# A change to a kernel

A Trainium2 kernel in Tile. Each change is traced through the code before it is run; then its result is given, and at the end why.

## The inputs

From the reference program:

~~~python
D_MODEL = 2048
BATCH = 1
SEQ = 256
DEPTH = 1
CHUNK = 64
Q_BLOCK = 128
ROPE_THETA = 10000.0
EPS = 1e-6
DA_HEADS = 8
DA_HEAD_DIM = 128
DA_V_DIM = 2 * DA_HEAD_DIM
DA_QK_WIDTH = DA_HEADS * 2 * DA_HEAD_DIM
DA_WIDTH = DA_HEADS * DA_V_DIM
RW_HEAD_DIM = 64
RW_HEADS = D_MODEL // RW_HEAD_DIM
RW_WIDTH = RW_HEADS * RW_HEAD_DIM
RW_DECAY_RANK = max(32, int(round(math.sqrt(D_MODEL) * 1.8 / 32)) * 32)
RW_AAA_RANK = max(32, int(round(math.sqrt(D_MODEL) * 1.8 / 32)) * 32)
RW_GATE_RANK = max(32, int(round(0.6 * D_MODEL ** 0.8 / 32)) * 32)
RW_GN_EPS = 1e-5 * RW_HEAD_DIM
RW_TOTAL = 3 * RW_WIDTH + RW_DECAY_RANK + RW_AAA_RANK + RW_GATE_RANK
D_FF = -(-8 * D_MODEL // (3 * 256)) * 256
OFF_DA_Q = 0
OFF_DA_K = OFF_DA_Q + DA_QK_WIDTH
OFF_DA_V = OFF_DA_K + DA_QK_WIDTH
OFF_RW = OFF_DA_V + DA_WIDTH
OFF_GATE = OFF_RW + RW_TOTAL
N_IN = OFF_GATE + 2 * D_MODEL
kernel_name = "hybrid_diffattn_rwkv7_gated_block"
_drawn_inputs = setup_inputs
def setup_inputs(seed: int = 0) -> dict:
    key = jax.random.key(seed)
    ks = jax.random.split(key, 28)
    L = DEPTH
    def nrm(k, shape, scale):
        return jax.random.normal(k, shape, jnp.float32) * scale
    return {
        "x": nrm(ks[0], (BATCH, SEQ, D_MODEL), 1.0),
        "w_in": nrm(ks[1], (L, D_MODEL, N_IN), D_MODEL ** -0.5),
        "b_gate": nrm(ks[2], (L, 2 * D_MODEL), 0.01),
        "g_mix_pre": 1.0 + nrm(ks[3], (L, D_MODEL), 0.05),
        "g_mix_post": 1.0 + nrm(ks[4], (L, D_MODEL), 0.05),
        "g_ffn_pre": 1.0 + nrm(ks[5], (L, D_MODEL), 0.05),
        "g_ffn_post": 1.0 + nrm(ks[6], (L, D_MODEL), 0.05),
        "da_lambda_q": nrm(ks[7], (L, 2, DA_HEAD_DIM), 0.1),
        "da_lambda_k": nrm(ks[8], (L, 2, DA_HEAD_DIM), 0.1),
        "da_subln_g": 1.0 + nrm(ks[9], (L, DA_V_DIM), 0.05),
        "rw_mu": jax.random.uniform(ks[10], (L, RW_TOTAL), jnp.float32),
        "rw_w0": jax.random.uniform(ks[11], (L, RW_WIDTH), jnp.float32, minval=-6.0, maxval=0.0),
        "rw_w_up": nrm(ks[12], (L, RW_DECAY_RANK, RW_WIDTH), 0.5 * RW_DECAY_RANK ** -0.5),
        "rw_a0": nrm(ks[13], (L, RW_WIDTH), 0.1),
        "rw_a_up": nrm(ks[14], (L, RW_AAA_RANK, RW_WIDTH), 0.5 * RW_AAA_RANK ** -0.5),
        "rw_g_up": nrm(ks[15], (L, RW_GATE_RANK, RW_WIDTH), RW_GATE_RANK ** -0.5),
        "rw_k_k": 0.85 + nrm(ks[16], (L, RW_WIDTH), 0.05),
        "rw_k_a": 1.0 + nrm(ks[17], (L, RW_WIDTH), 0.05),
        "rw_r_k": nrm(ks[18], (L, RW_HEADS, RW_HEAD_DIM), 0.1),
        "rw_ln_w": 1.0 + nrm(ks[19], (L, RW_WIDTH), 0.05),
        "rw_ln_b": nrm(ks[20], (L, RW_WIDTH), 0.01),
        "w_branch_a": nrm(ks[21], (L, DA_WIDTH, D_MODEL), DA_WIDTH ** -0.5),
        "w_branch_b": nrm(ks[22], (L, RW_WIDTH, D_MODEL), RW_WIDTH ** -0.5),
        "w_out": nrm(ks[23], (L, D_MODEL, D_MODEL), D_MODEL ** -0.5),
        "w_ffn_in": nrm(ks[24], (L, D_MODEL, 2 * D_FF), D_MODEL ** -0.5),
        "w_ffn_out": nrm(ks[25], (L, D_FF, D_MODEL), D_FF ** -0.5),
    }
def setup_inputs(seed=0):
    import zlib
    import numpy as np
    out = dict(_drawn_inputs(seed))
    spreads = {}
    factors = {'b_gate': 8.0, 'rw_w_up': 4.958, 'rw_a0': 2.768, 'rw_k_k': 3.264, 'rw_ln_b': 8.0}
    for name, (base, spread) in spreads.items():
        noise = np.random.default_rng([zlib.crc32(name.encode()), seed]).standard_normal(out[name].shape)
        drawn = base * np.exp(spread * noise) if base else spread * noise
        out[name] = __import__('jax').numpy.asarray(drawn.astype(out[name].dtype))
    for name, factor in factors.items():
        out[name] = (out[name] * factor).astype(out[name].dtype)
    return out
~~~

## The kernel

This version passes the check below. Parts that the changes do not touch are left out, as marked.

~~~python
import math
from contextlib import ExitStack
import numpy as np
import concourse.bass as bass
import concourse.tile as tile
from concourse import mybir
from concourse._compat import with_exitstack
F32 = mybir.dt.float32
F32R = mybir.dt.float32r
I32 = mybir.dt.int32
AF = mybir.ActivationFunctionType
ALU = mybir.AluOpType
AX = mybir.AxisListType
SGL = 5
WARM0 = 80
WARM1 = 20
WB = 2
YB = 2
GD = 4
STAG = 1.6
ORDER = [0, 1, 100, 2, 3, 101, 4, 5, 102, 6, 7, 103, 8, 9, 104, 10, 11, 105, 12, 13, 14, 15, 106, 107]
PINV, PCH = 0, -10000
P = 128
D = 2048
T = 256
NK = D // P
DFF = 5632
NF = DFF // P
NH = 8
NG = 16
CH = 64
NC = T // CH
KAPPA = math.exp(-0.5)
SCALE = 1.0 / math.sqrt(128.0)
LAMBDA_INIT = 0.8 - 0.6 * math.exp(0.0)
VS = {mybir.EngineType.DVE, mybir.EngineType.Activation}
NEG = float(np.finfo(np.float32).min)
RW_GN_EPS = 1e-5 * 64
EPS = 1e-6
BKC, UVC, ARC, SW = 256, 384, 512, 640
IW = 512
_VEC = [("mu_r", 16), ("mu_k", 16), ("mu_v", 16), ("mu_l", 4), ("w0", 16), ("a0", 16), ("k_k", 16),
        ("k_a", 16), ("r_k", 16), ("ln_w", 16), ("ln_b", 16), ("b_gate", 32), ("g_mix", 16),
        ("g_ffn", 16), ("subln", 2), ("lq", 2), ("lk", 2)]
VOFF, NV = {}, 0
# ... lines 46 to 48 left out
class Stack:
    def __init__(self, first, second, n):
        self.first, self.second, self.n = first, second, n
    def __getitem__(self, key):
        i = key[1]
        t, i = (self.first, i) if i < self.n else (self.second, i - self.n)
        return t[(key[0], i) + tuple(key[2:])]
@with_exitstack
def hybrid_block(ctx: ExitStack, tc: tile.TileContext, io):
    nc = tc.nc
    pool = ctx.enter_context
    const = pool(tc.tile_pool(name="const", bufs=1))
    ring = pool(tc.tile_pool(name="ring", bufs=3))
    dram = pool(tc.tile_pool(name="dram", bufs=1, space=bass.MemoryType.DRAM))
    psum = pool(tc.tile_pool(name="psum", bufs=2, space=bass.MemoryType.PSUM))
    def bank(tag):
        return psum.tile([P, 512], F32, tag=tag, name=tag, bufs={"acc": 3, "mm": 3, "tr": 2}[tag])
    hctx = ExitStack()
    const2 = hctx.enter_context(tc.tile_pool(name="const2", bufs=1, side="right", reuse_waits="tile"))
    cst = const2.tile([P, 4 * P + 3 * T + 2], F32, tag="cst", name="cst")
    bones = cst[:, 0:128]
    ones = cst[:, 128:256]
    gmask = cst[:, 256:384]
    cmat = cst[:, 384:512]
    cosT = cst[:, 512:768]
    sinT = cst[:, 768:1024]
    smask = cst[:, 1024:1280]
    hsel = cst[:, 1280:1282]
    ident = const.tile([P, P], F32, tag="ident", name="ident")
    vec = const.tile([P, NV], F32, tag="vec", name="vec")
    def v(name, i=0, n=1):
        return vec[:, VOFF[name] + i:VOFF[name] + i + n]
    mhalf = const.tile([P, 8], F32, tag="mhalf", name="mhalf")
    nc.gpsimd.memset(mhalf, -0.5)
    warm = const.tile([P, P], mybir.dt.bfloat16, tag="warm", name="warm")
    nc.vector.memset(warm, 1.0)
    def keep_warm(n):
        out = bank("acc")
        for _ in range(n):
            mm = nc.tensor.matmul(out[:, 0:P], lhsT=warm, rhs=warm, start=True, stop=True)
        return mm
    def unit_parts(src):
        raw = ring.tile([P, 1024], F32, tag="raw", name="raw", bufs=4)
        nc.sync.dma_start(out=raw, in_=src)
        hi = ring.tile([P, 1024], F32R, tag="hi", name="hi", bufs=4)
        lo = ring.tile([P, 1024], F32R, tag="lo", name="lo", bufs=4)
        return (hi, lo, lambda: nc.scalar.activation(hi, raw, AF.Copy),
                lambda: nc.vector.tensor_tensor(out=lo, in0=raw, in1=hi.bitcast(F32), op=ALU.subtract))
    def unit(src):
        hi, lo, fill_hi, fill_lo = unit_parts(src)
        with tc.high_priority(offset=3000):
            fill_hi()
            fill_lo()
        return hi, lo
    def step_t(out, hi, lo, kk, xT, k, nk):
        nc.tensor.matmul(out, lhsT=hi[:, kk * P:(kk + 1) * P], rhs=xT[:, k, :], start=(k == 0), stop=False)
        nc.tensor.matmul(out[:, 0:T], lhsT=lo[:, kk * P:(kk + 1) * P], rhs=xT[:, k, 0:T], start=False, stop=(k == nk - 1))
    def total(out):
        t = ring.tile([P, T], F32, tag="sum", name="sum", bufs=4)
        nc.scalar.copy(t, out[:, T:2 * T])
        nc.vector.tensor_tensor(out=t, in0=out[:, 0:T], in1=t, op=ALU.add)
        return t
    def project_t(src, base, xT, nk, tag="acc"):
        out = bank(tag)
        for u in range(nk // 8):
            hi, lo = unit(src[base * (nk // 8) + u])
            for kk in range(8):
                step_t(out, hi, lo, kk, xT, u * 8 + kk, nk)
        return total(out)
    def project_many(src, bases, xT, nk, first=None):
        outs = [bank("acc") for _ in bases]
        for u in range(nk // 8):
            ws = []
            for b in bases:
                ws.append(first.pop(0) if first else unit(src[b * (nk // 8) + u]))
            for kk in range(8):
                for out, (hi, lo) in zip(outs, ws):
                    step_t(out, hi, lo, kk, xT, u * 8 + kk, nk)
        return [total(out) for out in outs]
    def project_rows(outs, src, base, xT, nk, width, banks_shared=False, tail=0):
        per = 1024 // width
        n = nk // per
        def part(u, j, hi, lo):
            for kk in range(per):
                k = u * per + kk
                wh, wl = hi[:, kk * width:(kk + 1) * width], lo[:, kk * width:(kk + 1) * width]
                for jj in j:
                    xh = xT[:, k, jj * P:(jj + 1) * P]
                    xl = xT[:, k, T + jj * P:T + (jj + 1) * P]
                    for i, (x, w) in enumerate(((xh, wh), (xh, wl), (xl, wh))):
                        first = k == 0 and i == 0 and (jj == 0 or not banks_shared)
                        mm = nc.tensor.matmul(outs[jj], lhsT=x, rhs=w, start=first,
                                              stop=(k == nk - 1 and i == 2 and (jj == 1 or not banks_shared)))
            return mm
        held = []
        for u in range(n):
            hi, lo = unit(src[base + u])
            if u < n - tail:
                part(u, (0, 1), hi, lo)
            else:
                held.append((u, hi, lo))
        if tail:
            for u, hi, lo in held:
                mm = part(u, (0,), hi, lo)
            with tc.issue_after(mm.ins):
                for u, hi, lo in held:
                    part(u, (1,), hi, lo)
    def split(dst, src, scale=1.0):
        nc.scalar.activation(dst[:, 0:T], src, AF.Copy, scale=scale)
        nc.vector.scalar_tensor_tensor(out=dst[:, T:2 * T], in0=src, scalar=scale, in1=dst[:, 0:T].bitcast(F32),
                                       op0=ALU.mult, op1=ALU.subtract)
    def product(out, w, parts):
        terms = [t for i, x in parts for t in ((i, x[:, 0:T]), (i, x[:, T:2 * T]), (T + i, x[:, 0:T]))]
        for n, (i, x) in enumerate(terms):
            nc.tensor.matmul(out, lhsT=w[:, i:i + P], rhs=x, start=(n == 0), stop=(n == len(terms) - 1))
    def at(priority):
        return tc.high_priority(offset=tc.cur_priority - priority)
    def rsqrt_heads(small, sq, scale, add, floor, out, n=2):
        sp = bank("mm")
        for j in range(n):
            nc.tensor.matmul(sp[:, 2 * j:2 * j + 2], lhsT=sq[:, j * P:(j + 1) * P], rhs=hsel, start=True, stop=True)
        r = small.tile([P, 2 * n], F32, tag="rs_r", name="rs_r", bufs=2)
        if floor is None:
            nc.vector.tensor_scalar(out=r, in0=sp[:, 0:2 * n], scalar1=scale, scalar2=add, op0=ALU.mult, op1=ALU.add)
        else:
            nc.vector.tensor_scalar(out=r, in0=sp[:, 0:2 * n], scalar1=floor, scalar2=None, op0=ALU.max)
        q = small.tile([P, 2 * n], F32, tag="rs_q", name="rs_q", bufs=2)
        nc.gpsimd.tensor_tensor(out=q, in0=r, in1=mhalf[:, 0:2 * n], op=ALU.pow)
        e = small.tile([P, 2 * n, 64], F32, tag="rs_e", name="rs_e", bufs=4 // n)
        nc.scalar.copy(e, q[:, :, None].to_broadcast([P, 2 * n, 64]))
        for j in range(n):
            nc.tensor.transpose(out=out[:, j * P:(j + 1) * P], in_=e[:, 2 * j:2 * j + 2, :], identity=ident)
    def rstd_of(small, ss, n, eps, width=1):
        r = small.tile([P, width], F32, tag="rstd", name="rstd", bufs=2)
        nc.vector.tensor_scalar(out=r, in0=ss, scalar1=1.0 / n, scalar2=eps, op0=ALU.mult, op1=ALU.add)
        q = small.tile([P, width], F32, tag="rstdq", name="rstdq", bufs=2)
        nc.gpsimd.tensor_tensor(out=q, in0=r, in1=mhalf[:, 0:width], op=ALU.pow)
        return q
    def rstd_sum(small, parts, tag):
        ss = small.tile([P, 1], F32, tag=tag, name=tag, bufs=2)
        nc.vector.tensor_reduce(out=ss, in_=parts, axis=AX.X, op=ALU.add)
        return rstd_of(small, ss, D, EPS)
    class Norm:
        def __init__(self, work, x2, parts, xT, gain):
            self.work, self.x2, self.parts, self.xT, self.gain, self.q = work, x2, parts, xT, gain, {}
            self.xn = work.tile([P, 2, D], F32, tag="xn", name="xn")
        def rstd(self, j):
            self.q[j] = rstd_sum(self.work, self.parts[:, j], "ss")
        def scaled(self, j, i, engine):
            cs = slice(i * T, (i + 1) * T)
            if engine is nc.scalar:
                nc.scalar.activation(self.xn[:, j, cs], self.x2[:, j, cs], AF.Copy, scale=self.q[j])
            else:
                engine.tensor_scalar(out=self.xn[:, j, cs], in0=self.x2[:, j, cs], scalar1=self.q[j], scalar2=None, op0=ALU.mult)
        def out(self, i):
            for k in (2 * i, 2 * i + 1):
                tp = bank("tr" if k % 5 in (1, 3) else "mm")[:, 0:T]
                for j in range(2):
                    nc.tensor.transpose(out=tp[:, j * P:(j + 1) * P], in_=self.xn[:, j, k * P:(k + 1) * P], identity=ident)
                split(self.xT[:, k], tp, scale=v(self.gain, k))
        def finish(self, extra):
            self.scaled(1, 0, nc.vector)
            self.scaled(1, 1, nc.scalar)
            self.scaled(1, 2, nc.vector)
            for i in range(-1, 8):
                if i >= 0:
                    self.out(i)
                for f in extra.get(i, ()):
                    f()
                if 0 <= i and i + 3 < 8:
                    self.scaled(1, i + 3, nc.vector if i % 2 else nc.scalar)
    def post_norm_add(work, src, xT, nk, y, x2, gain, done, between=None, tail=None):
        gb = work.tile([P, D], F32, tag="gb", name="gb")
        nc.scalar.dma_start(out=gb, in_=gain)
        ssl = work.tile([P, 2, 4], F32, tag="ssl", name="ssl")
        slabs = [slice(sl * 512, (sl + 1) * 512) for sl in range(4)]
        def squares(acc, sl, j):
            nc.scalar.activation(y[:, j, slabs[sl]], acc[j], AF.Square, accum_out=ssl[:, j, sl:sl + 1])
        def gained(acc, sl, j):
            nc.vector.tensor_tensor(out=y[:, j, slabs[sl]], in0=acc[j], in1=gb[:, slabs[sl]], op=ALU.mult)
        def add(sl, j, q):
            cs = slabs[sl]
            nc.vector.scalar_tensor_tensor(out=x2[:, j, cs], in0=y[:, j, cs], scalar=q, in1=x2[:, j, cs], op0=ALU.mult, op1=ALU.add)
        for sl in range(4):
            acc = [bank("acc"), bank("acc")]
            project_rows(acc, src, sl * (nk // 2), xT, nk, 512, tail=3 if sl == 3 else 0)
            if sl < 3:
                for j in range(2):
# ... lines 237 to 240 left out
        pre = work.tile([P, 2], F32, tag="pre", name="pre")
        nc.vector.tensor_reduce(out=pre, in_=ssl[:, :, 0:3], axis=AX.X, op=ALU.add)
        nc.vector.tensor_scalar(out=pre, in0=pre, scalar1=1.0 / D, scalar2=EPS, op0=ALU.mult, op1=ALU.add)
        def rstd(j):
            r = work.tile([P, 1], F32, tag="rstd", name="rstd", bufs=2)
            nc.vector.tensor_scalar(out=r, in0=ssl[:, j, 3:4], scalar1=1.0 / D, scalar2=pre[:, j:j + 1], op0=ALU.mult, op1=ALU.add)
            q = work.tile([P, 1], F32, tag="rstdq", name="rstdq", bufs=2)
            nc.gpsimd.tensor_tensor(out=q, in0=r, in1=mhalf[:, 0:1], op=ALU.pow)
            return q
        with tc.high_priority(offset=4000), tc.manual_schedule(engines=VS):
# ... lines 251 to 267 left out
    img = [dram.tile([NC, P, 2, IW], F32, tag=f"img{p}", name=f"img{p}") for p in range(NG // 2)]
    tb_d = [dram.tile([64, CH, P], F32, tag=f"tb{b}", name=f"tb{b}") for b in range(2)]
    oa_d = dram.tile([P, NK, T], F32, tag="oa_d", name="oa_d")
    bv_d = dram.tile([P, NK, T], F32, tag="bv_d", name="bv_d")
    ob_d = dram.tile([P, NK, T], F32, tag="ob_d", name="ob_d")
    pcs = const2.tile([64, NC - 2, NG, 2], F32, tag="pcs", name="pcs")
    sg = const2.tile([P, 2, 2 * T], F32R, tag="sg", name="sg")
    with tc.tile_pool(name="hpool", bufs=1) as hpool:
        hT = hpool.tile([P, NK, 2 * T], F32R, tag="H", name="hT")
        with tc.tile_pool(name="pre", bufs=1) as pre:
            keep_warm(WARM0)
            x_sb = pre.tile([P, 2, D], F32, tag="x", name="x_sb")
            xsq = pre.tile([P, 512], F32, tag="xsq", name="xsq")
            ssl = pre.tile([P, 2, 4], F32, tag="ssp", name="ssp")
# ... lines 282 to 298 left out
        omu = const2.tile([P, 52], F32, tag="omu", name="omu")
        nc.vector.tensor_scalar(out=omu, in0=vec[:, 0:52], scalar1=-1.0, scalar2=1.0, op0=ALU.mult, op1=ALU.add)
        hb = const2.tile([P, 64], F32, tag="hb", name="hb")
        nc.vector.tensor_scalar(out=hb[:, 0:32], in0=v("w0", 0, 32), scalar1=0.5, scalar2=None, op0=ALU.mult)
        nc.vector.tensor_scalar(out=hb[:, 32:64], in0=v("b_gate", 0, 32), scalar1=0.5, scalar2=None, op0=ALU.mult)
        hka = const2.tile([P, 34], F32, tag="hka", name="hka")
# ... lines 305 to 307 left out
        arena = hpool.tile([P, 8192], F32, tag="X", name="arena")
# ... lines 309 to 311 left out
        def inv_load(b):
            for s in range(0, CH, 16):
                for q in range(2):
                    nc.scalar.dma_start(out=lt[q * 64:(q + 1) * 64, s:s + 16], in_=tb_d[b][:, s:s + 16, 0:CH])
        def inv_step(b, s):
            n, m = s // 2 + 1, CH - 1 - s
            tv = tmi[:, 0:n * m].rearrange("p (j t) -> p j t", j=n)
            nc.vector.tensor_tensor(out=tv, in0=xt[:, 0:n, s:s + 1].to_broadcast([P, n, m]),
                                    in1=lt[:, s:s + 1, s + 1:CH].to_broadcast([P, n, m]), op=ALU.mult)
            nc.vector.tensor_tensor(out=xt[:, 0:n, s + 1:CH], in0=xt[:, 0:n, s + 1:CH], in1=tv, op=ALU.add)
        def inv_begin(b):
            nc.gpsimd.memset(xt, 0.0)
            f = xt.rearrange("p a b -> p (a b)")
            nc.gpsimd.memset(f[0:64, 0::CH + 2], 1.0)
            nc.gpsimd.memset(f[64:128, 1::CH + 2], 1.0)
        def inv_store(b):
            for q in range(2):
                nc.scalar.dma_start(out=tb_d[b][:, q:CH:2, 0:CH], in_=xt[q * 64:(q + 1) * 64])
        with tc.tile_pool(name="att", bufs=2) as w2, tc.tile_pool(name="mix1", bufs=2) as w1:
            def tmp(tag, shape=(P, T), bufs=2):
                return w1.tile(list(shape), F32, tag=tag, name=tag, bufs=bufs)
            def shifted(out, ps, i):
                nc.scalar.activation(out, ps, AF.Copy, scale=omu[:, i:i + 1])
                nc.vector.scalar_tensor_tensor(out=out[:, 1:T], in0=ps[:, 0:T - 1], scalar=vec[:, i:i + 1],
                                               in1=out[:, 1:T], op0=ALU.mult, op1=ALU.add)
            tw = w1.tile([P, 2 * T], F32R, tag="tw", name="tw", bufs=1)
            al = w1.tile([P, 2 * T], F32R, tag="al", name="al", bufs=1)
            accs = project_many(io["w_inb"], [48, 49, 50], hT, NK, [w[0:2] for w in first])
            nc.sync.dma_start(out=cst, in_=io["cst"])
            bonesr = w1.tile([P, P], F32R, tag="bonesr", name="bonesr", bufs=1)
# ... lines 342 to 355 left out
            lam = const.tile([P, 3], F32, tag="lam", name="lam")
# ... lines 357 to 359 left out
            lex = const.tile([P, 2], F32, tag="lex", name="lex")
            nc.scalar.activation(lex, lps[:, 0:2], AF.Exp)
            nc.vector.tensor_tensor(out=lam[:, 2:3], in0=lex[:, 1:2], in1=lex[:, 0:1], op=ALU.subtract)
            nlam = const.tile([P, 1], F32, tag="nlam", name="nlam")
            nc.vector.tensor_scalar(out=nlam, in0=lam[:, 2:3], scalar1=-LAMBDA_INIT, scalar2=None, op0=ALU.add)
            def rwkv_prep(g):
# ... lines 366 to 368 left out
                ups = w1.tile([P, 2 * T], F32R, tag="ups", name="ups", bufs=1)
# ... lines 370 to 414 left out
                rk = w1.tile([P, 2 * T], F32R, tag="rk", name="rk", bufs=1)
                split(rk, km)
                bm = bank("mm")
                for i in range(2):
                    nc.tensor.matmul(bm[:, 0:T], lhsT=bonesr, rhs=rk[:, i * T:(i + 1) * T], start=(i == 0), stop=(i == 1))
                bv = tmp("sq")
                nc.vector.tensor_tensor(out=bv, in0=bm[:, 0:T], in1=vv, op=ALU.mult)
                nc.gpsimd.dma_start(out=bv_d[:, g, :], in_=bv)
                nc.gpsimd.memset(stg[0:64, :, UVC:UVC + P], 0.0)
                tv = bank("tr")
                for c in range(NC):
                    nc.tensor.matmul(tv[64:128, c * P:(c + 1) * P], lhsT=vv[:, c * CH:(c + 1) * CH], rhs=cmat, start=True, stop=True)
                nc.scalar.copy(stg[64:128, :, UVC:UVC + P], tv[64:128].rearrange("p (c t) -> p c t", c=NC))
                gp = [bank("mm"), bank("mm")]
                for h in range(2):
                    for c in range(NC):
                        nc.tensor.matmul(gp[h][:, c * P:(c + 1) * P], lhsT=bk[h * 64:(h + 1) * 64, c, :],
                                         rhs=stg[h * 64:(h + 1) * 64, c, ARC:ARC + 2 * CH], start=True, stop=True)
                for h in range(2):
                    nc.vector.tensor_tensor(out=stg[:, :, h * P:(h + 1) * P], in0=gp[h].rearrange("p (c t) -> p c t", c=NC),
                                            in1=gmask[:, None, :].to_broadcast([P, NC, P]), op=ALU.mult)
                tp = bank("tr")
                for c in range(NC):
                    nc.tensor.transpose(out=tp[:, c * P:(c + 1) * P], in_=bkp[:, c, :], identity=ident)
# ... lines 439 to 441 left out
                for h in range(2):
                    nc.scalar.dma_start(out=tb[2 * (g % 2) + h, :, g % 8 // 2], in_=stg[0:64, :, h * P:(h + 1) * P])
                    nc.sync.dma_start(out=im[0:64, :, h * P:(h + 1) * P], in_=stg[h * 64:(h + 1) * 64, :, ARC:ARC + P])
                nc.gpsimd.dma_start(out=im[64:128, :, 0:2 * P], in_=stg[64:128, :, 0:2 * P])
                nc.gpsimd.dma_start(out=im[:, :, BKC:BKC + 2 * P], in_=stg[:, :, BKC:BKC + 2 * P])
            def attention(h):
                def tmp(tag, shape=(P, T), bufs=2):
                    return w2.tile(list(shape), F32, tag=tag, name=tag, bufs=bufs)
                qk = []
                for i in range(4):
                    acc = project_t(io["w_inb"], 52 + 4 * h + i, hT, NK)
                    m1 = tmp("m1")
                    nc.vector.tensor_tensor(out=m1, in0=acc, in1=cosT, op=ALU.mult)
# ... lines 455 to 457 left out
                    t = tmp(f"qk{i}", bufs=1)
                    nc.gpsimd.tensor_tensor(out=t, in0=m1, in1=m2, op=ALU.add)
                    qk.append(t)
                va = bank("acc")
                project_rows([va[:, 0:256], va[:, 256:512]], io["w_inv"], 4 * h, hT, NK, 256, banks_shared=True)
                vs = tmp("vs", (P, 2, 256))
                nc.scalar.copy(vs, va.rearrange("p (j e) -> p j e", j=2))
                ptp = bank("tr")
                for qt in range(2):
                    nk = P * (qt + 1)
                    sb = bank("mm")
                    s = sb.rearrange("p (c k) -> p c k", c=2)[:, :, 0:nk]
                    for c in range(2):
                        nc.tensor.matmul(s[:, c], lhsT=qk[c][:, qt * P:(qt + 1) * P], rhs=qk[2 + c][:, 0:nk], start=True, stop=True)
                    nc.vector.memset(s[0:64, :, nk - 64:nk], NEG)
                    mx = tmp("mx", (P, 2))
                    nc.vector.tensor_reduce(out=mx, in_=s, axis=AX.X, op=ALU.max)
                    nc.vector.tensor_scalar(out=mx, in0=mx, scalar1=-SCALE, scalar2=None, op0=ALU.mult)
                    pe = tmp("pe", (P, 2, 256))
                    z = tmp("z", (P, 2))
                    for c in range(2):
                        nc.scalar.activation(pe[:, c, 0:nk], s[:, c], AF.Exp, scale=SCALE, bias=mx[:, c:c + 1], accum_out=z[:, c:c + 1])
                    nc.vector.reciprocal(z, z)
                    nc.vector.tensor_tensor(out=z[:, 1:2], in0=z[:, 1:2], in1=nlam, op=ALU.mult)
                    nc.scalar.activation(pe[:, 1, 0:nk], pe[:, 1, 0:nk], AF.Copy, scale=z[:, 1:2])
                    nc.vector.scalar_tensor_tensor(out=pe[:, 0, 0:nk], in0=pe[:, 0, 0:nk], scalar=z[:, 0:1], in1=pe[:, 1, 0:nk],
                                                   op0=ALU.mult, op1=ALU.add)
                    for kt in range(qt + 1):
                        nc.tensor.transpose(out=ptp[:, (qt + kt) * P:(qt + kt + 1) * P], in_=pe[:, 0, kt * P:(kt + 1) * P], identity=ident)
                pT = tmp("pT", (P, 3 * P))
                nc.scalar.copy(pT, ptp[:, 0:3 * P])
                ob = bank("mm")
                nc.tensor.matmul(ob[:, 0:256], lhsT=pT[:, 0:P], rhs=vs[:, 0], start=True, stop=True)
                nc.tensor.matmul(ob[:, 256:512], lhsT=pT[:, P:2 * P], rhs=vs[:, 0], start=True, stop=False)
# ... lines 492 to 497 left out
                for j in range(2):
                    nc.scalar.activation(os_[:, j], ob[:, j * 256:(j + 1) * 256], AF.Copy, scale=q[:, j:j + 1])
                tp = bank("tr")
                for f in range(2):
                    for j in range(2):
                        nc.tensor.transpose(out=tp[:, f * T + j * P:f * T + (j + 1) * P], in_=os_[:, j, f * P:(f + 1) * P], identity=ident)
                oT = tmp("oT", (P, 2, T), bufs=1)
                for f in range(2):
                    nc.scalar.activation(oT[:, f], tp[:, f * T:(f + 1) * T], AF.Copy, scale=hka[:, 32 + f:33 + f])
                nc.gpsimd.dma_start(out=oa_d[:, 2 * h:2 * h + 2, :], in_=oT)
            inv_begin(0)
            steps = list(range(CH - 1))
            p_inv = None
            for item in ORDER:
                if item >= 100:
# ... lines 513 to 517 left out
                if g == 7:
                    inv_load(0)
                for s in [steps.pop(0) for _ in range(min(len(steps), 8))] if g >= 8 else []:
                    inv_step(0, s)
            inv_store(0)
        opool = hctx.enter_context(tc.tile_pool(name="opool", bufs=1, side="right", reuse_waits="tile"))
        gts = opool.tile([P, 32, T], F32, tag="gts", name="gts")
        p_mid = tc.cur_priority
        def reload_split(dst, src, n):
            for k in range(0, n, 4):
                raw = ring.tile([P, 1024], F32, tag="raw", name="raw", bufs=4)
                nc.sync.dma_start(out=raw, in_=src[:, k:k + 4, :])
                for kk in range(4):
                    split(dst[:, k + kk], raw[:, kk * T:(kk + 1) * T])
        with at(p_inv + PINV):
            inv_begin(1)
            inv_load(1)
            for s in range(CH - 1):
                inv_step(1, s)
            inv_store(1)
        for j in range(32):
            acc = project_t(io["w_inb"], 84 + j, hT, NK)
            nc.scalar.activation(gts[:, j], acc, AF.Tanh, scale=0.5, bias=hb[:, 32 + j:33 + j])
        oaT = hpool.tile([P, NK, 2 * T], F32R, tag="X", name="oaT")
        with at(p_mid + 1000):
            reload_split(oaT, oa_d, NK)
        for j in range(NK):
            acc = project_t(io["w_ba"], j, oaT, NK)
            nc.vector.scalar_tensor_tensor(out=gts[:, j], in0=gts[:, j], scalar=1.0, in1=acc, op0=ALU.add, op1=ALU.mult)
        obT = hpool.tile([P, NK, 2 * T], F32R, tag="H", name="obT")
        with tc.tile_pool(name="chain", bufs=2, reuse_waits="tile") as cp:
            def chunk(p, c, ck, tb, y, nxt):
                wk, yb = bank("mm"), bank("tr")
                heads = [(g, h, (2 * g + h) * CH) for g in range(2) for h in range(2)]
                for g, h, o in heads:
                    nc.tensor.matmul(wk[0:64, o:o + CH], lhsT=ck[:, g, h * P:h * P + CH],
                                     rhs=ck[:, g, UVC + h * CH:UVC + (h + 1) * CH], start=True, stop=True)
                w = cp.tile([64, 2 * P], F32, tag="w", name="w", bufs=WB)
                nc.scalar.copy(w, wk[0:64, 0:2 * P])
                for g, h, o in heads:
                    nc.tensor.matmul(yb[h * 64:(h + 1) * 64, g * CH:(g + 1) * CH], lhsT=ck[:, g, UVC + h * CH:UVC + (h + 1) * CH],
                                     rhs=ck[:, g, h * P + CH:(h + 1) * P], start=(g == 0), stop=False)
                state = ck[0:64, :, UVC:UVC + P]
                if 0 < c < NC - 1:
                    st = cp.tile([P, 2 * P], F32, tag="st", name="st", bufs=WB)
                    nc.gpsimd.tensor_tensor(out=st[64:128].rearrange("p (g h e) -> p g h e", g=2, h=2),
                                            in0=state.rearrange("p g (h e) -> p g h e", h=2),
                                            in1=pcs[:, c - 1, 2 * p:2 * p + 2, :, None].to_broadcast([64, 2, 2, CH]), op=ALU.mult)
                for g, h, o in heads:
                    nc.tensor.matmul(wk[0:64, 2 * P + o:2 * P + o + CH], lhsT=tb[:, 2 * g + h, 0:CH], rhs=w[:, o:o + CH], start=True, stop=True)
                nc.vector.tensor_copy(state, wk[0:64, 2 * P:4 * P].rearrange("p (g e) -> p g e", g=2))
                if nxt is not None:
                    for g, h, o in heads:
                        nc.tensor.matmul(wk[64:128, o:o + CH], lhsT=ck[:, g, BKC + h * CH:BKC + (h + 1) * CH],
                                         rhs=ck[:, g, UVC + h * CH:UVC + (h + 1) * CH], start=True, stop=True)
                    new, sp = nxt[0:64, :, UVC:UVC + P], wk[64:128, 0:2 * P].rearrange("p (g e) -> p g e", g=2)
                    if c:
                        nc.vector.tensor_tensor(out=new, in0=sp, in1=st[64:128].rearrange("p (g e) -> p g e", g=2), op=ALU.add)
                    else:
                        nc.vector.tensor_copy(new, sp)
                for g, h, o in heads:
                    nc.tensor.matmul(yb[h * 64:(h + 1) * 64, g * CH:(g + 1) * CH], lhsT=ck[0:64, g, UVC + h * CH:UVC + (h + 1) * CH],
                                     rhs=tb[:, 2 * g + h, CH:P], start=False, stop=(g == 1))
                nc.scalar.copy(y[:, :, c * CH:(c + 1) * CH], yb[:, 0:P].rearrange("p (g t) -> p g t", g=2))
            def finish(p, y):
                def tmp(tag, bufs=1):
                    return cp.tile([P, 2, T], F32, tag=tag, name=tag, bufs=bufs)
                yf = y.rearrange("p g t -> p (g t)")
                sq = tmp("ysq")
                nc.scalar.activation(sq, y, AF.Square)
                up = tmp("upg")
                nc.sync.dma_start(out=up, in_=io["up_g"][2 * p:2 * p + 2].rearrange("g p t -> p g t"))
                bv = tmp("bv")
                nc.sync.dma_start(out=bv, in_=bv_d[:, 2 * p:2 * p + 2, :])
                vp, gate = bank("mm"), bank("mm")
                rsqrt_heads(cp, sq.rearrange("p g t -> p (g t)"), 1.0 / 64, RW_GN_EPS, None, vp, 4)
                nc.vector.tensor_tensor(out=yf, in0=yf, in1=vp, op=ALU.mult)
                for g in range(2):
                    ups = cp.tile([P, 2 * T], F32R, tag="ups", name="ups", bufs=1)
                    split(ups, up[:, g])
                    product(gate[:, g * T:(g + 1) * T], ups, [(0, sg[:, 0]), (P, sg[:, 1])])
                    nc.vector.tensor_scalar(out=y[:, g], in0=y[:, g], scalar1=v("ln_w", 2 * p + g), scalar2=v("ln_b", 2 * p + g),
                                            op0=ALU.mult, op1=ALU.add)
                nc.gpsimd.tensor_tensor(out=y, in0=y, in1=bv, op=ALU.add)
                nc.vector.tensor_tensor(out=yf, in0=yf, in1=gate, op=ALU.mult)
                if p < GD:
                    nc.gpsimd.dma_start(out=ob_d[:, 2 * p:2 * p + 2, :], in_=y)
                else:
                    for g in range(2):
                        split(obT[:, 2 * p + g], y[:, g])
            def chain_load(p, c):
                ck = cp.tile([P, 2, IW], F32, tag="ck", name="ck", bufs=SGL)
                nc.gpsimd.dma_start(out=ck, in_=img[p][c])
                tb = cp.tile([64, 4, P], F32, tag="tb", name="tb", bufs=SGL)
                nc.sync.dma_start(out=tb, in_=tb_d[p // 4].rearrange("(p c h) s t -> p c s h t", c=NC, h=4)[p % 4, c])
                return ck, tb
            with at(p_mid + PCH):
                ys, cks = {}, {}
                for _, p, c in sorted((p * STAG + c, p, c) for p in range(NG // 2) for c in range(NC)):
                    if c == 0:
                        ys[p] = cp.tile([P, 2, T], F32, tag="y", name="y", bufs=YB)
                        cks[p] = chain_load(p, 0)
                    nxt = chain_load(p, c + 1) if c < NC - 1 else None
                    chunk(p, c, *cks[p], ys[p], nxt and nxt[0])
                    cks[p] = nxt
                    if c == NC - 1:
                        finish(p, ys[p])
        mixT = hpool.tile([P, NK, 2 * T], F32R, tag="X", name="mixT")
        with tc.tile_pool(name="mrg", bufs=2) as mp:
            reload_split(obT, ob_d, 2 * GD)
            accs = project_many(io["w_bb"], [0, 1, 2], obT, NK)
            for j in range(NK):
                acc = accs[j] if j < 3 else project_t(io["w_bb"], j, obT, NK, "mm" if j == 3 else "acc")
                t = mp.tile([P, T], F32, tag="mg", name="mg")
                nc.vector.scalar_tensor_tensor(out=t, in0=gts[:, 16 + j], scalar=1.0, in1=acc, op0=ALU.add, op1=ALU.mult)
                nc.vector.tensor_tensor(out=t, in0=t, in1=gts[:, j], op=ALU.add)
                split(mixT[:, j], t, scale=0.5)
        hctx.close()
        xpool = hctx.enter_context(tc.tile_pool(name="xpool", bufs=1, side="right", reuse_waits="tile"))
        x2 = xpool.tile([P, 2, D], F32, tag="x2", name="x2")
        with tc.tile_pool(name="outp", bufs=1) as wp:
            for j in range(2):
                nc.scalar.dma_start(out=x2[:, j], in_=io["x"][j * P:(j + 1) * P, :])
            y = wp.tile([P, 2, D], F32, tag="yy", name="yy")
            h2T = hpool.tile([P, NK, 2 * T], F32R, tag="H", name="h2T")
            ss2 = wp.tile([P, 2, 4], F32, tag="ss2", name="ss2")
            def summed(j, sl, cs):
                nc.scalar.activation(y[:, j, cs], x2[:, j, cs], AF.Square, accum_out=ss2[:, j, sl:sl + 1])
            norm = Norm(wp, x2, ss2, h2T, "g_ffn")
            first = []
            def prepare_first():
                first.append(unit(io["w_f1"][0]))
                first.extend(unit_parts(io["w_f1"][i]) for i in (2, 4, 1))
                def between():
                    norm.rstd(0)
                    first[1][2]()
                    norm.scaled(0, 0, nc.scalar)
                    norm.scaled(0, 1, nc.scalar)
                return between
            def tail():
                for i in (2, 3):
                    norm.scaled(0, i, nc.vector)
                norm.rstd(1)
                for i in (4, 5):
                    norm.scaled(0, i, nc.vector)
                first[2][2]()
                for i in (6, 7):
                    norm.scaled(0, i, nc.scalar)
                norm.finish({-1: [first[1][3]], 1: [first[2][3]], 4: [first[3][2]], 5: [first[3][3]]})
            post_norm_add(wp, io["w_out"], mixT, NK, y, x2, io["gp_mix"], summed, prepare_first, tail)
        with tc.tile_pool(name="ffn", bufs=1) as fp:
            f0 = hpool.tile([P, NK, 2 * T], F32R, tag="X", name="f0")
            f1 = fp.tile([P, NF - NK, 2 * T], F32R, tag="f1", name="f1")
            fT = Stack(f0, f1, NK)
            accs = project_many(io["w_f1"], [0, 1, 2], h2T, NK, [w[0:2] for w in first])
            for j in range(NF):
                a1 = accs[2 * j] if j < 2 else project_t(io["w_f1"], 2 * j, h2T, NK)
                a2 = accs[1] if j < 1 else project_t(io["w_f1"], 2 * j + 1, h2T, NK, "mm" if j == 1 else "acc")
                t = fp.tile([P, T], F32, tag="sl", name="sl", bufs=2)
                nc.scalar.activation(t, a1, AF.Tanh, scale=0.5)
                nc.vector.scalar_tensor_tensor(out=t, in0=t, scalar=1.0, in1=a1, op0=ALU.add, op1=ALU.mult)
                nc.vector.tensor_tensor(out=t, in0=t, in1=a2, op=ALU.mult)
                split(fT[:, j], t, scale=0.5)
            yo = hpool.tile([P, 2, D], F32, tag="H", name="yo")
            def store(j, sl, cs):
                q = nc.sync if sl % 2 else nc.scalar
                q.dma_start(out=io["out"][j * P:(j + 1) * P, cs], in_=x2[:, j, cs])
            post_norm_add(fp, io["w_f2"], fT, NF, yo, x2, io["gp_ffn"], store)
        hctx.close()
def _units_t(w):
    k, n = w.shape
    return w.reshape(k // 1024, 8, P, n // P, P).transpose(3, 0, 2, 1, 4).reshape(-1, P, 1024)
def _units_rows(w, width):
    k, n = w.shape
    per = 1024 // width
    return w.reshape(k // (per * P), per, P, n // width, width).transpose(3, 0, 2, 1, 4).reshape(-1, P, 1024)
def _constants():
    s = np.arange(CH)
    strict = (s[:, None] < s[None, :]).astype(np.float32)
    incl = (s[:, None] <= s[None, :]).astype(np.float32)
    half = np.concatenate([strict, incl], axis=1)
    gmask = np.concatenate([half, half], axis=0)
    bones = np.kron(np.eye(2, dtype=np.float32), np.ones((64, 64), np.float32))
    f = np.float32
    inv = (f(10000.0) ** (-np.arange(64, dtype=f) / f(64))).astype(f)
    ang = np.arange(T, dtype=f)[None, :] * inv[:, None]
    cos, sin = np.cos(ang).astype(f), np.sin(ang).astype(f)
    smask = np.ones((P, T), f)
    smask[:, ::CH] = 0
    return np.ascontiguousarray(np.concatenate(
        [bones, np.ones((P, P), f), gmask, np.eye(P, dtype=f) - bones / f(64), np.concatenate([cos, cos]),
         np.concatenate([sin, -sin]), smask, bones[:, ::64]], axis=1))
def prepare(x, w_in, b_gate, g_mix_pre, g_mix_post, g_ffn_pre, g_ffn_post, da_lambda_q, da_lambda_k, da_subln_g,
# ... lines 711 to 713 left out
    w = np.asarray(w_in)[0]
    rw, gate = 3 * 2048, 3 * 2048 + 3 * 2048 + 448
    z = lambda *s: np.zeros(s, np.float32)
    lo = rw + 3 * 2048
    low = np.concatenate([w[:, lo:lo + 96], z(D, 32), w[:, lo + 96:lo + 192], z(D, 32), w[:, lo + 192:lo + 448]], axis=1)
    cols = []
    for g in range(NG):
        cols += [w[:, rw + i * 2048 + g * P:rw + i * 2048 + (g + 1) * P] for i in range(3)]
    cols.append(low)
    for h in range(NH):
        cols += [w[:, h * 256:(h + 1) * 256], w[:, 2048 + h * 256:2048 + (h + 1) * 256]]
    cols.append(w[:, gate:gate + 4096])
    fm = lambda t: np.asarray(t).reshape(-1, P).T
    mu = np.asarray(rw_mu)[0]
    mul = np.concatenate([mu[6144:6240], z(32), mu[6240:6336], z(32), mu[6336:6592]])
# ... lines 729 to 735 left out
    wf = np.concatenate([wf[:, :DFF].reshape(D, NF, 1, P), wf[:, DFF:].reshape(D, NF, 1, P)], axis=2).reshape(D, 2 * DFF)
    bc = lambda t: a(np.broadcast_to(np.asarray(t)[0][None, :], (P, D)))
    return {
        "x": a(np.asarray(x)[0]),
        "ident": np.eye(P, dtype=np.float32),
        "cst": _constants(),
        "vec": a(vec),
        "w_inb": a(_units_t(np.concatenate(cols, axis=1))),
        "w_inv": a(_units_rows(w[:, 4096:6144], 256)),
        "up_wa": a(np.concatenate([wu, au], axis=2).transpose(1, 0, 2)),
        "up_g": a(gu.transpose(2, 1, 0, 3).reshape(NG, P, 2 * P)),
        "w_ba": a(_units_t(np.asarray(w_branch_a)[0])),
        "w_bb": a(_units_t(np.asarray(w_branch_b)[0])),
# ... lines 749 to 754 left out
def kernel(**inputs):
    import concourse.bacc as bacc
    from concourse.bass_utils import run_bass_kernel_spmd
    arrays = prepare(**inputs)
    nc = bacc.Bacc("TRN2", target_bir_lowering=False, num_devices=1)
    io = {n: nc.dram_tensor(n, t.shape, mybir.dt.from_np(t.dtype), kind="ExternalInput").ap() for n, t in arrays.items()}
    io["out"] = nc.dram_tensor("out", (T, D), F32, kind="ExternalOutput").ap()
    with tile.TileContext(nc, schedule_with_timeline_sim=True) as tc:
        hybrid_block(tc, io)
    r = run_bass_kernel_spmd(nc, [arrays], core_ids=[0])
    return r.results[0]["out"].reshape(1, T, D)
~~~

## The check

Each version is built for the chip and then run in the instruction-level simulator with its race detector on. The run must end, and the outputs must be finite and agree with the reference within bounds. A version can fail by a data race, a semaphore race, a deadlock, NaN or inf, wrong values, a read of memory that it has not written, or a refusal by the build. The simulator fills memory that was never written with NaN and refuses most reads of bytes that still belong to an earlier tile. Tile gives a tile its slot at its first write; tiles of one tag take their slots in the order in which the code first writes them, while other ready work may be reordered; a deadlock over slots is found when the kernel is built.

## Change 1, to the kernel above

~~~diff
--- before.py
+++ after.py
@@ -14,6 +14,8 @@
 SGL = 5
 WARM0 = 80
 WARM1 = 20
+PSUB = 16
+ZC = 2
 WB = 2
 YB = 2
 GD = 4
@@ -87,15 +89,15 @@
         for _ in range(n):
             mm = nc.tensor.matmul(out[:, 0:P], lhsT=warm, rhs=warm, start=True, stop=True)
         return mm
-    def unit_parts(src):
+    def unit_parts(src, sub=None):
         raw = ring.tile([P, 1024], F32, tag="raw", name="raw", bufs=4)
         nc.sync.dma_start(out=raw, in_=src)
         hi = ring.tile([P, 1024], F32R, tag="hi", name="hi", bufs=4)
         lo = ring.tile([P, 1024], F32R, tag="lo", name="lo", bufs=4)
         return (hi, lo, lambda: nc.scalar.activation(hi, raw, AF.Copy),
-                lambda: nc.vector.tensor_tensor(out=lo, in0=raw, in1=hi.bitcast(F32), op=ALU.subtract))
-    def unit(src):
-        hi, lo, fill_hi, fill_lo = unit_parts(src)
+                lambda: (sub or nc.vector).tensor_tensor(out=lo, in0=raw, in1=hi.bitcast(F32), op=ALU.subtract))
+    def unit(src, sub=None):
+        hi, lo, fill_hi, fill_lo = unit_parts(src, sub)
         with tc.high_priority(offset=3000):
             fill_hi()
             fill_lo()
@@ -108,10 +110,10 @@
         nc.scalar.copy(t, out[:, T:2 * T])
         nc.vector.tensor_tensor(out=t, in0=out[:, 0:T], in1=t, op=ALU.add)
         return t
-    def project_t(src, base, xT, nk, tag="acc"):
+    def project_t(src, base, xT, nk, tag="acc", subs=()):
         out = bank(tag)
         for u in range(nk // 8):
-            hi, lo = unit(src[base * (nk // 8) + u])
+            hi, lo = unit(src[base * (nk // 8) + u], nc.gpsimd if u in subs else None)
             for kk in range(8):
                 step_t(out, hi, lo, kk, xT, u * 8 + kk, nk)
         return total(out)
@@ -536,7 +538,7 @@
                 inv_step(1, s)
             inv_store(1)
         for j in range(32):
-            acc = project_t(io["w_inb"], 84 + j, hT, NK)
+            acc = project_t(io["w_inb"], 84 + j, hT, NK, subs=(1,) if j < PSUB else ())
             nc.scalar.activation(gts[:, j], acc, AF.Tanh, scale=0.5, bias=hb[:, 32 + j:33 + j])
         oaT = hpool.tile([P, NK, 2 * T], F32R, tag="X", name="oaT")
         with at(p_mid + 1000):
@@ -579,27 +581,30 @@
                     nc.tensor.matmul(yb[h * 64:(h + 1) * 64, g * CH:(g + 1) * CH], lhsT=ck[0:64, g, UVC + h * CH:UVC + (h + 1) * CH],
                                      rhs=tb[:, 2 * g + h, CH:P], start=False, stop=(g == 1))
                 nc.scalar.copy(y[:, :, c * CH:(c + 1) * CH], yb[:, 0:P].rearrange("p (g t) -> p g t", g=2))
-            def finish(p, y):
-                def tmp(tag, bufs=1):
-                    return cp.tile([P, 2, T], F32, tag=tag, name=tag, bufs=bufs)
+            def tmp(tag):
+                return cp.tile([P, 2, T], F32, tag=tag, name=tag, bufs=1)
+            def gains(p):
+                z0, z1 = tmp("z0"), tmp("z1")
+                nc.sync.dma_start(out=z1, in_=io["up_g"][2 * p:2 * p + 2].rearrange("g p t -> p g t"))
+                nc.sync.dma_start(out=z0, in_=bv_d[:, 2 * p:2 * p + 2, :])
+                gate = bank("mm")
+                for g in range(2):
+                    ups = cp.tile([P, 2 * T], F32R, tag="ups", name="ups", bufs=1)
+                    split(ups, z1[:, g])
+                    product(gate[:, g * T:(g + 1) * T], ups, [(0, sg[:, 0]), (P, sg[:, 1])])
+                    gt = gate[:, g * T:(g + 1) * T]
+                    nc.scalar.activation(z1[:, g], gt, AF.Copy, scale=v("ln_w", 2 * p + g))
+                    nc.vector.scalar_tensor_tensor(out=z0[:, g], in0=z0[:, g], scalar=v("ln_b", 2 * p + g), in1=gt, op0=ALU.add, op1=ALU.mult)
+                return z0, z1
+            def finish(p, y, z0, z1):
                 yf = y.rearrange("p g t -> p (g t)")
                 sq = tmp("ysq")
                 nc.scalar.activation(sq, y, AF.Square)
-                up = tmp("upg")
-                nc.sync.dma_start(out=up, in_=io["up_g"][2 * p:2 * p + 2].rearrange("g p t -> p g t"))
-                bv = tmp("bv")
-                nc.sync.dma_start(out=bv, in_=bv_d[:, 2 * p:2 * p + 2, :])
-                vp, gate = bank("mm"), bank("mm")
+                vp = bank("mm")
                 rsqrt_heads(cp, sq.rearrange("p g t -> p (g t)"), 1.0 / 64, RW_GN_EPS, None, vp, 4)
                 nc.vector.tensor_tensor(out=yf, in0=yf, in1=vp, op=ALU.mult)
-                for g in range(2):
-                    ups = cp.tile([P, 2 * T], F32R, tag="ups", name="ups", bufs=1)
-                    split(ups, up[:, g])
-                    product(gate[:, g * T:(g + 1) * T], ups, [(0, sg[:, 0]), (P, sg[:, 1])])
-                    nc.vector.tensor_scalar(out=y[:, g], in0=y[:, g], scalar1=v("ln_w", 2 * p + g), scalar2=v("ln_b", 2 * p + g),
-                                            op0=ALU.mult, op1=ALU.add)
-                nc.gpsimd.tensor_tensor(out=y, in0=y, in1=bv, op=ALU.add)
-                nc.vector.tensor_tensor(out=yf, in0=yf, in1=gate, op=ALU.mult)
+                nc.vector.tensor_tensor(out=yf, in0=yf, in1=z1.rearrange("p g t -> p (g t)"), op=ALU.mult)
+                nc.vector.tensor_tensor(out=yf, in0=yf, in1=z0.rearrange("p g t -> p (g t)"), op=ALU.add)
                 if p < GD:
                     nc.gpsimd.dma_start(out=ob_d[:, 2 * p:2 * p + 2, :], in_=y)
                 else:
@@ -612,7 +617,7 @@
                 nc.sync.dma_start(out=tb, in_=tb_d[p // 4].rearrange("(p c h) s t -> p c s h t", c=NC, h=4)[p % 4, c])
                 return ck, tb
             with at(p_mid + PCH):
-                ys, cks = {}, {}
+                ys, cks, zs = {}, {}, {}
                 for _, p, c in sorted((p * STAG + c, p, c) for p in range(NG // 2) for c in range(NC)):
                     if c == 0:
                         ys[p] = cp.tile([P, 2, T], F32, tag="y", name="y", bufs=YB)
@@ -620,8 +625,10 @@
                     nxt = chain_load(p, c + 1) if c < NC - 1 else None
                     chunk(p, c, *cks[p], ys[p], nxt and nxt[0])
                     cks[p] = nxt
+                    if c == ZC:
+                        zs[p] = gains(p)
                     if c == NC - 1:
-                        finish(p, ys[p])
+                        finish(p, ys[p], *zs[p])
         mixT = hpool.tile([P, NK, 2 * T], F32R, tag="X", name="mixT")
         with tc.tile_pool(name="mrg", bufs=2) as mp:
             reload_split(obT, ob_d, 2 * GD)
~~~

### Trace

1. The diff, hunk by hunk.
   - Constants: `PSUB = 16`, `ZC = 2`.
   - `unit_parts` and `unit` gain `sub`. The subtract into `lo` (ring tag "lo", F32R, 4 slots) may issue on `nc.gpsimd`.
   - `project_t` gains `subs`; the second unit (u = 1) of a call may use GpSimd.
   - Gate loop: j = 0..15 pass `subs=(1,)`, j = 16..31 pass `()`.
   - Chain pool: `tmp` moves out of `finish`. A new `gains(p)` uses tags "z0", "z1", "ups" and one "mm" bank. `finish` loses "upg", "bv", its gate bank, the affine, and the GpSimd add.
   - Driver: a `zs` dict; `gains(p)` is called after chunk c = 2, and `finish` takes its results.

2. The defaults. `first.extend(unit_parts(io["w_f1"][i]) for i in (2, 4, 1))` passes no `sub`, so `(sub or nc.vector)` resolves to the vector engine there. `sub` is a parameter of each call, so the lambda binds that call's value and no late-binding slip exists. For the gates `nk // 8` = 2, so u takes 0 and 1. u = 0 subtracts on VectorE, and u = 1 on GpSimd for j below 16.

3. Is the GpSimd subtract legal? Its operands are `raw` (SBUF, F32), `hi.bitcast(F32)` (SBUF) and `lo` (SBUF, F32R), with no PSUM among them. The Trainium skill's PSUM page bars GpSimd from PSUM only. Passing lines already issue `nc.gpsimd.tensor_tensor` with `add` and `pow` on F32. What is new in the printed lines is a `subtract`, and an F32R output, from this engine. The Trainium skill does not say whether a builder check treats F32R from GpSimd differently. In value, `lo` is the small residue of a rounded `hi`, so the numbers would survive either rounding. This remains a residual doubt about the builder, with no line against it.

4. Does the second engine upset the ring? Gate j = 0 writes lo slot 0 (VectorE) and slot 1 (GpSimd); j = 1 writes slots 2 and 3; j = 2 returns to slot 0 after the eight `step_t` matmuls that read it. First writes of tag "lo" now alternate engines. Slot reuse waits on the matmul readers, and Tile supplies those waits whichever engine writes. At j = 16 both units return to VectorE, and slot 0 waits on the readers of j = 14's u = 0. GpSimd leaves no instruction half ordered: `lo` is consumed by TensorE through a semaphore. In this subtract each Q7 core reads and writes its own partitions, and its inputs come from a DMA and ScalarE, so the Trainium skill's warning about a Pool instruction that reads what a different core wrote in the preceding one does not reach it.

5. Could the Pool queue close a circle? It also carries `nc.gpsimd.dma_start(out=ck, in_=img[p][c])`, which waits for a "ck" slot freed by an earlier chunk's matmuls on TensorE, while gate matmuls on TensorE wait for `lo`. The two streams share both queues. The subtract needs `raw`, `hi` and a free lo slot; that slot is freed by the matmuls of an earlier unit. An instruction is placed once the ones it depends on are placed, so both queues follow one topological order and no cycle arises.

6. The order of `gains` and `finish`, from key p·1.6 + c: (0,0) 0, (0,1) 1, (1,0) 1.6, (0,2) 2 with gains(0), (1,1) 2.6, (0,3) 3 with finish(0), (2,0) 3.2, (1,2) 3.6 with gains(1), (2,1) 4.2, (1,3) 4.6 with finish(1). In general gains(p+1) falls at 1.6p + 3.6 and finish(p) at 1.6p + 3. For the last, gains(7) falls at 13.2 after finish(6) at 12.6, and finish(7) at 14.2. So the single slots of "z0" and "z1" are always read out by an earlier line before the next first write. `zs[p]` is filled at c = 2, before its use at c = 3.

7. Are two z tiles alive in a way that blocks "mm"? Three banks exist. Between gains(0) and finish(0) only SBUF tiles are held: `gate` is read by the ACT copy and the VectorE op and then released. Chunk (1,1)'s `wk` takes its bank after gate's first write, which needs z1's DMA and `split`, neither of which needs a later chunk. In `finish`, `vp` and the `sp` of `rsqrt_heads` make two banks, one fewer than before. `sp` is written before `vp`, and the two plus one outstanding `wk` fit three. No slot cycle appears.

8. "ups" has one slot. g = 1's split waits for g = 0's six product matmuls, which do not wait for g = 1. That closes at `product(gate[:, g * T:(g + 1) * T], ups, ...)`.

9. The gate bank is now read between its two halves. ACT and VectorE both read columns 0:256 while TensorE may want to write 256:512 of the same bank. The Trainium skill's PSUM page makes any two of these engines on one bank and quadrant a collision. Here all accesses are of one tile, and Tile orders same-bank pairs of two engines within a tensor, so the accesses are serial. The g = 1 group's `start` clears the bits of the whole bank, but g = 0's group has ended, and clearing leaves data intact. No partial sum is lost.

10. z1 is overwritten in place: `split(ups, z1[:, g])` reads z1[:, g], then the product, then `nc.scalar.activation(z1[:, g], gt, ...)`. The write depends on `gt`, which depends on `ups`, which depends on both split reads. For g = 1, z1[:, 1] is untouched by g = 0's write. Both halves hold DMA data before they are read, and `bv_d` and `sg` have the same producers as before.

11. Operands of the new ops. The activation takes a [P, 1] scale from `v`, as `split(self.xT[:, k], tp, scale=v(self.gain, k))` does. The VectorE op has one PSUM input (`gt`), z0 in SBUF, and a pointer scalar in SBUF, all starting at partition 0. The final multiply and add take two SBUF inputs, both at partition 0, so no quadrants differ.

12. Algebra. Before: (n·ln_w + ln_b + bv)·gate. After: z1 = gate·ln_w and z0 = (bv + ln_b)·gate, with y = n·z1 + z0. These are equal up to rounding. In the scalar op the order is add then mult, so (z0 + ln_b)·gt holds. The index 2p + g is unchanged.

13. Space. Before: "ysq", "upg" and "bv" at 2 KiB a partition each; after: "ysq", "z0" and "z1" at the same size. Growth is zero. The removed GpSimd add took y before a GpSimd DMA; that DMA reads y after a VectorE write, as before, and the dependency on `y` carries the wait.

14. Weighing. No fault follows from the printed lines. The riskiest access is the shared gate bank between ACT, VectorE and the g = 1 matmuls, closed because all of them use the one tile `gate = bank("mm")`. What is left is the F32R write from GpSimd, where a refusal is conceivable but nothing printed supports it. The forecast is a pass.

Verdict before the run: it passes the check (chance of passing: 88 in 100).

### Result

The version passed the check.

## Why change 1 passed

A near version deadlocked:

~~~text
DeadlockException: Deadlock detected!
Tile z1_10624 (needed by I-10625, InstDMACopy from kernel.py::588) is waiting for a slot of tag 'z1' (without tag= or offset=, a tile's tag is its name) of pool 'chain' (bufs=1); all of that tag's slots are held by z1_10495.
Tile z0_10623 (needed by I-10626, InstDMACopy from kernel.py::589) is waiting for a slot of tag 'z0' (without tag= or offset=, a tile's tag is its name) of pool 'chain' (bufs=1); all of that tag's slots are held by z0_10494.
[cut]
~~~

From that version to this one:

~~~diff
--- before.py
+++ after.py
@@ -16,5 +16,5 @@
 WARM1 = 20
 PSUB = 16
-ZC = 1
+ZC = 2
 WB = 2
 YB = 2
~~~

The change could most easily have broken at the single slots of "z0" and "z1" (`bufs=1`). A slot is free for `gains(p+1)` only once `finish(p)` has read its tiles. In the key `p * STAG + c`, `ZC = 2` puts `gains(p+1)` at 1.6p + 3.6, after `finish(p)` at 1.6p + 3, so `if c == ZC:` keeps every reuse behind the last readers.

With `ZC = 1` the key is 1.6p + 2.6, so the code writes `gains(1)` (2.6) before `chunk(0, 3)` and `finish(0)` (3). The message shows this for the tags: z1_10624 and z0_10623, wanted by the DMAs I-10625 and I-10626, wait on slots held by z1_10495 and z0_10494.

Other ready work may be reordered, so the code order alone does not close the circle. The part after the cut is not shown, but a likely closing link is the "mm" tag: first writes follow code order, so `chunk(0, 3)`'s `wk` stands behind the `gate` of `gains(1)`, which needs z1. `finish(0)`, which frees z1, needs `chunk(0, 3)`. The order rule is a stated fact of the build, and the held slots come from the message. The deadlock is found when the kernel is built, so nothing reached a chip.

The trace in hindsight. Step 6 decided it: the keys 1.6p + 3.6 and 1.6p + 3, and 13.2, 12.6 and 14.2 for the last ones, recount correctly, and the near version breaks exactly that order. Step 5 is false as an argument: "no cycle arises" was drawn from dependencies being placed first. Slot waits and the order of first writes add edges of their own, and the near version does deadlock at the build. Step 14 names the gate bank as "the riskiest access"; the slot order of step 6 was the riskier place. The pass settles the doubt of steps 3 and 14 for the build and the simulator: an F32R subtract on GpSimd is accepted. A chip run of it is not run. The lines that fill `sg`, which step 10 mentions, are left out; the change does not touch them.

To carry over. When tiles with one slot are written in one stage and read in a later one of an interleaved loop, compare the sort keys of the next item's writer and this item's last reader, and check which shared tags stand between them in code order.
